# Weight tiles g1 and g2 loaded in two column halves, with a reworked table of landing counts for the weight semaphores

A Trainium2 kernel in raw Bass, reviewed for correctness before it was run.

## The reference

~~~python
import math
import jax, jax.numpy as jnp
from jax import lax
import numpy as np
D_MODEL = 1024
BATCH = 1
SEQ = 256
DEPTH = 1
DEC_BATCH = 8
DEC_SEQ = 1
PAST_LEN = 2048
PAGE_SIZE = 128
N_META = 16
DN_HEADS = 4
DN_DK = 128
DN_DV = 128
DN_QK_W = DN_HEADS * DN_DK
DN_V_W = DN_HEADS * DN_DV
DN_CONV = 4
DN_CHUNK = 64
RW_HEADS = 8
RW_N = 64
RW_W = RW_HEADS * RW_N
RW_W_RANK = 64
RW_A_RANK = 64
RW_G_RANK = 128
PEER_HEADS = 8
PEER_NKEYS = 128
PEER_N = PEER_NKEYS * PEER_NKEYS
PEER_QDIM = 256
PEER_HALF = PEER_QDIM // 2
PEER_TOPK = 16
PEER_BLOCK = 256
NORM_EPS = 1e-6
GN_EPS = 64e-5
N_QKV = 2 * DN_QK_W + DN_V_W
O_Z = N_QKV
O_BETA = O_Z + DN_V_W
O_ALPHA = O_BETA + DN_HEADS
O_RW = O_ALPHA + DN_HEADS
N_RW = 3 * RW_W + RW_W_RANK + RW_A_RANK + RW_G_RANK
O_GATE = O_RW + N_RW
N_IN = O_GATE + 2 * D_MODEL
kernel_name = 'hybrid_deltanet_rwkv7_peer_meta_step'
def rmsnorm(x, g):
    xf = x.astype(jnp.float32)
    y = xf * lax.rsqrt(jnp.mean(xf * xf, -1, keepdims=True) + NORM_EPS) * g.astype(jnp.float32)
    return y.astype(x.dtype)
def l2norm(x):
    xf = x.astype(jnp.float32)
    return xf * lax.rsqrt(jnp.sum(xf * xf, -1, keepdims=True) + 1e-6)
def short_conv(u, buf, w):
    T = u.shape[1]
    up = jnp.concatenate([buf.astype(u.dtype), u], axis=1)
    y = up[:, 0:T] * w[0]
    for j in range(1, DN_CONV):
        y = y + up[:, j:j + T] * w[j]
    return jax.nn.silu(y), up[:, T:]
def dn_step(S, inp):
    q, k, v, g, beta = inp
    S = S * jnp.exp(g)[..., None, None]
    kv = jnp.einsum('bhkv,bhk->bhv', S, k)
    delta = (v - kv) * beta[..., None]
    S = S + k[..., :, None] * delta[..., None, :]
    return S, jnp.einsum('bhkv,bhk->bhv', S, q)
def dn_chunk(S, q, k, v, g, beta):
    L = q.shape[2]
    G = jnp.cumsum(g, -1)
    tri = jnp.tril(jnp.ones((L, L), bool))
    strict = jnp.tril(jnp.ones((L, L), bool), -1)
    decay = jnp.exp(jnp.where(tri, G[..., :, None] - G[..., None, :], -jnp.inf))
    kb = k * beta[..., None]
    A = jnp.where(strict, jnp.einsum('bhik,bhjk->bhij', kb, k) * decay, 0.0) + jnp.eye(L, dtype=q.dtype)
    rhs = jnp.concatenate([v * beta[..., None], kb * jnp.exp(G)[..., None]], -1)
    sol = lax.linalg.triangular_solve(A, rhs, left_side=True, lower=True, unit_diagonal=True)
    u, w = sol[..., :DN_DV], sol[..., DN_DV:]
    v_new = u - jnp.einsum('bhlk,bhkv->bhlv', w, S)
    qk = jnp.where(tri, jnp.einsum('bhik,bhjk->bhij', q, k) * decay, 0.0)
    o = jnp.einsum('bhlk,bhkv->bhlv', q * jnp.exp(G)[..., None], S) + jnp.einsum('bhij,bhjv->bhiv', qk, v_new)
    G_last = G[..., -1:]
    S = S * jnp.exp(G_last)[..., None] + jnp.einsum('bhlk,bhlv->bhkv', k * jnp.exp(G_last - G)[..., None], v_new)
    return S, o
def dn_chunked(S, q, k, v, g, beta, lead):
    B, H, T = g.shape
    S, o_lead = dn_chunk(S, q[:, :, :lead], k[:, :, :lead], v[:, :, :lead], g[:, :, :lead], beta[:, :, :lead])
    nc = (T - lead) // DN_CHUNK
    def split(a):
        a = a[:, :, lead:]
        return jnp.moveaxis(a.reshape((B, H, nc, DN_CHUNK) + a.shape[3:]), 2, 0)
    S, o_rest = lax.scan(lambda s, c: dn_chunk(s, *c), S, tuple(split(a) for a in (q, k, v, g, beta)))
    o_rest = jnp.moveaxis(o_rest, 0, 2).reshape(B, H, nc * DN_CHUNK, DN_DV)
    return S, jnp.concatenate([o_lead, o_rest], axis=2)
def rw_step(S, inp):
    r, w, k, v, a, b = inp
    sa = jnp.einsum('bhvk,bhk->bhv', S, a)
    S = S * w[:, :, None, :] + sa[..., :, None] * b[..., None, :] + v[..., :, None] * k[..., None, :]
    return S, jnp.einsum('bhvk,bhk->bhv', S, r)
def token_mixer(xn, conv_buf, s_dn, shift_buf, s_rw, p, lead):
    B, T, _ = xn.shape
    f32 = jnp.float32
    P = xn @ p['w_in']
    qkv, conv_new = short_conv(P[..., :N_QKV], conv_buf, p['dn_conv_w'])
    q = l2norm(qkv[..., :DN_QK_W].reshape(B, T, DN_HEADS, DN_DK)) * (DN_DK ** -0.5)
    k = l2norm(qkv[..., DN_QK_W:2 * DN_QK_W].reshape(B, T, DN_HEADS, DN_DK))
    v = qkv[..., 2 * DN_QK_W:].reshape(B, T, DN_HEADS, DN_DV).astype(f32)
    beta = jax.nn.sigmoid(P[..., O_BETA:O_ALPHA].astype(f32))
    g = -jnp.exp(p['dn_a_log'].astype(f32)) * jax.nn.softplus(P[..., O_ALPHA:O_RW].astype(f32) + p['dn_dt_bias'])
    S0 = s_dn.astype(f32)
    if lead is None:
        tm = lambda a: jnp.moveaxis(a, 1, 0)
        s_dn_new, o = lax.scan(dn_step, S0, (tm(q), tm(k), tm(v), tm(g), tm(beta)))
        o = jnp.moveaxis(o, 0, 1)
    else:
        hm = lambda a: jnp.moveaxis(a, 2, 1)
        s_dn_new, o = dn_chunked(S0, hm(q), hm(k), hm(v), hm(g), hm(beta), lead)
        o = jnp.moveaxis(o, 1, 2)
    z = P[..., O_Z:O_BETA].reshape(B, T, DN_HEADS, DN_DV).astype(f32)
    o_dn = (rmsnorm(o, p['dn_norm_w']) * jax.nn.silu(z)).reshape(B, T, DN_V_W).astype(xn.dtype)
    prw = P[..., O_RW:O_GATE]
    prev = jnp.concatenate([shift_buf.astype(prw.dtype), prw[:, :-1]], axis=1)
    mix = (prw + (prev - prw) * p['rw_mu']).astype(f32)
    shift_new = prw[:, -1:]
    c0 = 3 * RW_W
    r = mix[..., :RW_W]
    kr = mix[..., RW_W:2 * RW_W]
    vr = mix[..., 2 * RW_W:c0]
    wl = mix[..., c0:c0 + RW_W_RANK]
    al = mix[..., c0 + RW_W_RANK:c0 + RW_W_RANK + RW_A_RANK]
    gl = mix[..., c0 + RW_W_RANK + RW_A_RANK:]
    w_log = -jax.nn.softplus(-(p['rw_w0'] + jnp.tanh(wl) @ p['rw_w2'])) - 0.5
    decay = jnp.exp(-jnp.exp(w_log))
    a = jax.nn.sigmoid(p['rw_a0'] + al @ p['rw_a2'])
    gate = jax.nn.sigmoid(gl) @ p['rw_g2']
    hs = lambda t: t.reshape(B, T, RW_HEADS, RW_N)
    kk = l2norm(hs(kr * p['rw_k_k']))
    kr = kr * (1.0 + (a - 1.0) * p['rw_k_a'])
    r_h, k_h, v_h, a_h, w_h = hs(r), hs(kr), hs(vr), hs(a), hs(decay)
    tm = lambda t: jnp.moveaxis(t, 1, 0)
    s_rw_new, y = lax.scan(rw_step, s_rw.astype(f32), (tm(r_h), tm(w_h), tm(k_h), tm(v_h), tm(-kk), tm(kk * a_h)))
    y = jnp.moveaxis(y, 0, 1)
    mu = jnp.mean(y, -1, keepdims=True)
    var = jnp.mean(jnp.square(y - mu), -1, keepdims=True)
    y = ((y - mu) * lax.rsqrt(var + GN_EPS)).reshape(B, T, RW_W) * p['rw_gn_w'] + p['rw_gn_b']
    bonus = (jnp.sum(r_h * k_h * p['rw_r_k'], -1, keepdims=True) * v_h).reshape(B, T, RW_W)
    o_rw = ((y + bonus) * gate).astype(xn.dtype)
    ga = jax.nn.sigmoid(P[..., O_GATE:O_GATE + D_MODEL])
    gb = jax.nn.sigmoid(P[..., O_GATE + D_MODEL:])
    m = ga * (o_dn @ p['w_up_dn']) + gb * (o_rw @ p['w_up_rw'])
    out = m @ p['w_out']
    return out, (conv_new, s_dn_new.astype(s_dn.dtype), shift_new, s_rw_new.astype(s_rw.dtype))
def peer_ffn(x, wq, keys, u_tab, v_tab):
    M, D = x.shape
    nb = -(-M // PEER_BLOCK)
    xp = jnp.pad(x, ((0, nb * PEER_BLOCK - M), (0, 0))).reshape(nb, PEER_BLOCK, D)
    K = PEER_TOPK
    def block(xb):
        q = (xb @ wq).reshape(PEER_BLOCK, PEER_HEADS, 2, PEER_HALF)
        s = jnp.einsum('thpc,hpnc->thpn', q, keys)
        sv, si = lax.top_k(s, K)
        cand = (sv[:, :, 0, :, None] + sv[:, :, 1, None, :]).reshape(PEER_BLOCK, PEER_HEADS, K * K)
        cidx = (si[:, :, 0, :, None] * PEER_NKEYS + si[:, :, 1, None, :]).reshape(PEER_BLOCK, PEER_HEADS, K * K)
        cv, ci = lax.top_k(cand, K)
        eidx = jnp.take_along_axis(cidx, ci, -1)
        gates = jax.nn.softmax(cv.astype(jnp.float32), -1)
        h = jax.nn.gelu(jnp.einsum('thkd,td->thk', u_tab[eidx], xb).astype(jnp.float32))
        return jnp.einsum('thk,thkd->td', (gates * h).astype(xb.dtype), v_tab[eidx])
    return lax.map(block, xp).reshape(nb * PEER_BLOCK, D)[:M]
def layer(h, states, p, lead):
    conv_buf, s_dn, shift_buf, s_rw = states
    mix, new = token_mixer(rmsnorm(h, p['ln1']), conv_buf, s_dn, shift_buf, s_rw, p, lead)
    h = h + mix.astype(h.dtype)
    B, T, D = h.shape
    f = peer_ffn(rmsnorm(h, p['ln2']).reshape(B * T, D), p['peer_wq'], p['peer_keys'], p['peer_u'], p['peer_v'])
    return h + f.reshape(B, T, D).astype(h.dtype), new
def setup_inputs(seed: int = 0) -> dict:
    key = jax.random.key(seed)
    ks = iter(jax.random.split(key, 48))
    nrm = lambda shape, scale: jax.random.normal(next(ks), shape, jnp.float32) * scale
    L = DEPTH
    d = {}
    d['x_prompt'] = nrm((BATCH, SEQ, D_MODEL), 1.0)
    d['x_sample'] = nrm((DEC_BATCH, DEC_SEQ, D_MODEL), 1.0)
    d['cache_dn_conv'] = nrm((L, DEC_BATCH, DN_CONV - 1, N_QKV), 1.0)
    d['state_dn'] = nrm((L, DEC_BATCH, DN_HEADS, DN_DK, DN_DV), 0.3)
    d['cache_rw_shift'] = nrm((L, DEC_BATCH, 1, N_RW), 1.0)
    d['state_rw'] = nrm((L, DEC_BATCH, RW_HEADS, RW_N, RW_N), 1.0)
    d['meta_tokens'] = nrm((N_META, D_MODEL), 1.0)
    d['ln1'] = 1.0 + nrm((L, D_MODEL), 0.02)
    d['w_in'] = nrm((L, D_MODEL, N_IN), D_MODEL ** -0.5)
    d['dn_conv_w'] = nrm((L, DN_CONV, N_QKV), DN_CONV ** -0.5)
    d['dn_a_log'] = jnp.log(jax.random.uniform(next(ks), (L, DN_HEADS), jnp.float32, 1.0, 16.0))
    dt = jnp.exp(jax.random.uniform(next(ks), (L, DN_HEADS), jnp.float32, math.log(1e-3), math.log(1e-1)))
    d['dn_dt_bias'] = dt + jnp.log(-jnp.expm1(-dt))
    d['dn_norm_w'] = 1.0 + nrm((L, DN_DV), 0.02)
    d['rw_mu'] = jax.random.uniform(next(ks), (L, N_RW), jnp.float32, 0.0, 1.0)
    d['rw_w0'] = jax.random.uniform(next(ks), (L, RW_W), jnp.float32, -6.0, 1.0)
    d['rw_w2'] = nrm((L, RW_W_RANK, RW_W), 0.5 * RW_W_RANK ** -0.5)
    d['rw_a0'] = nrm((L, RW_W), 0.1)
    d['rw_a2'] = nrm((L, RW_A_RANK, RW_W), RW_A_RANK ** -0.5)
    d['rw_g2'] = nrm((L, RW_G_RANK, RW_W), RW_G_RANK ** -0.5)
    d['rw_k_k'] = 0.85 + nrm((L, RW_W), 0.02)
    d['rw_k_a'] = 1.0 + nrm((L, RW_W), 0.02)
    d['rw_r_k'] = nrm((L, RW_HEADS, RW_N), 0.1)
    d['rw_gn_w'] = 1.0 + nrm((L, RW_W), 0.02)
    d['rw_gn_b'] = nrm((L, RW_W), 0.02)
    d['w_up_dn'] = nrm((L, DN_V_W, D_MODEL), DN_V_W ** -0.5)
    d['w_up_rw'] = nrm((L, RW_W, D_MODEL), RW_W ** -0.5)
    d['w_out'] = nrm((L, D_MODEL, D_MODEL), D_MODEL ** -0.5)
    d['ln2'] = 1.0 + nrm((L, D_MODEL), 0.02)
    d['peer_wq'] = nrm((L, D_MODEL, PEER_HEADS * PEER_QDIM), D_MODEL ** -0.5)
    d['peer_keys'] = nrm((L, PEER_HEADS, 2, PEER_NKEYS, PEER_HALF), PEER_HALF ** -0.5)
    d['peer_u'] = nrm((L, PEER_N, D_MODEL), D_MODEL ** -0.5)
    d['peer_v'] = nrm((L, PEER_N, D_MODEL), PEER_HEADS ** -0.5)
    d['ln_f'] = 1.0 + nrm((D_MODEL,), 0.02)
    return d
def reference(x_prompt, x_sample, cache_dn_conv, state_dn, cache_rw_shift, state_rw, meta_tokens, ln1, w_in, dn_conv_w, dn_a_log, dn_dt_bias, dn_norm_w, rw_mu, rw_w0, rw_w2, rw_a0, rw_a2, rw_g2, rw_k_k, rw_k_a, rw_r_k, rw_gn_w, rw_gn_b, w_up_dn, w_up_rw, w_out, ln2, peer_wq, peer_keys, peer_u, peer_v, ln_f):
    Bp = x_prompt.shape[0]
    dt = x_prompt.dtype
    hp = jnp.concatenate([jnp.broadcast_to(meta_tokens.astype(dt), (Bp, N_META, D_MODEL)), x_prompt], axis=1)
    hs = x_sample
    zero_states = (jnp.zeros((Bp, DN_CONV - 1, N_QKV), dt), jnp.zeros((Bp, DN_HEADS, DN_DK, DN_DV), dt),
                   jnp.zeros((Bp, 1, N_RW), dt), jnp.zeros((Bp, RW_HEADS, RW_N, RW_N), dt))
    new_p, new_s = [], []
    for l in range(DEPTH):
        p = dict(ln1=ln1[l], w_in=w_in[l], dn_conv_w=dn_conv_w[l], dn_a_log=dn_a_log[l], dn_dt_bias=dn_dt_bias[l],
                 dn_norm_w=dn_norm_w[l], rw_mu=rw_mu[l], rw_w0=rw_w0[l], rw_w2=rw_w2[l], rw_a0=rw_a0[l],
                 rw_a2=rw_a2[l], rw_g2=rw_g2[l], rw_k_k=rw_k_k[l], rw_k_a=rw_k_a[l], rw_r_k=rw_r_k[l],
                 rw_gn_w=rw_gn_w[l], rw_gn_b=rw_gn_b[l], w_up_dn=w_up_dn[l], w_up_rw=w_up_rw[l], w_out=w_out[l],
                 ln2=ln2[l], peer_wq=peer_wq[l], peer_keys=peer_keys[l], peer_u=peer_u[l], peer_v=peer_v[l])
        hp, st_p = layer(hp, zero_states, p, N_META)
        hs, st_s = layer(hs, (cache_dn_conv[l], state_dn[l], cache_rw_shift[l], state_rw[l]), p, None)
        new_p.append(st_p)
        new_s.append(st_s)
    y_prompt = rmsnorm(hp[:, N_META:], ln_f)
    y_sample = rmsnorm(hs, ln_f)
    p_conv, p_dn, p_shift, p_rw = [jnp.stack(t) for t in zip(*new_p)]
    s_conv, s_dn, s_shift, s_rw = [jnp.stack(t) for t in zip(*new_s)]
    return (y_prompt, y_sample, p_conv, p_dn, p_shift, p_rw, s_conv, s_dn, s_shift, s_rw)
_drawn_inputs = setup_inputs
def setup_inputs(seed=0):
    import zlib
    import numpy as np
    out = dict(_drawn_inputs(seed))
    spreads = {}
    factors = {'rw_k_k': 10.953,
     'rw_k_a': 2.756,
     'rw_gn_w': 3.953,
     'rw_gn_b': 11.059,
     'ln_f': 7.367,
     'dn_norm_w': 6.673,
     'ln2': 3.34}
    for name, (base, spread) in spreads.items():
        noise = np.random.default_rng([zlib.crc32(name.encode()), seed]).standard_normal(out[name].shape)
        drawn = base * np.exp(spread * noise) if base else spread * noise
        out[name] = __import__('jax').numpy.asarray(drawn.astype(out[name].dtype))
    for name, factor in factors.items():
        out[name] = (out[name] * factor).astype(out[name].dtype)
    return out
~~~

## The kernel before

This version passed the check below.

Parts that the change does not touch are left out, as marked.

~~~python
from contextlib import ExitStack
import concourse.bass as bass
from concourse import mybir
F32 = mybir.dt.float32
U32 = mybir.dt.uint32
ALU = mybir.AluOpType
ACT = mybir.ActivationFunctionType
AX = mybir.AxisListType.X
D = 1024
KT = D // 128
SEQ, META, NS = 256, 16, 8
PAD = 16
TC, NCH = 96, 3
NP = TC * NCH
NC = NP + NS
T0 = PAD + META
NX = NC - T0
DH, DK = 4, 128
RH, RN = 8, 64
NQKV, OZ, OBETA, ORW, NRW = 1536, 1536, 2048, 2056, 1792
OGATE = ORW + NRW
PH, PK, PT = 8, 128, 16
SLOT = 4096
NCAND = 54
PAIRS = [(0, 1, 16), (1, 1, 8), (2, 2, 5), (4, 4, 3), (8, 8, 1)]
LEVELS = 6
EDEC = float(2.718281828459045 ** -0.5)
GELU_C = 0.7978845608028654
NEG = -3.0e38
PAR = [("ln1", 8), ("conv", 48), ("mu", 14), ("w0", 4), ("a0", 4), ("k_k", 4), ("k_a", 4), ("r_k", 4),
       ("gn_w", 4), ("gn_b", 4), ("dn_norm", 1)]
PAR_AT = {name: sum(n for _, n in PAR[:i]) for i, (name, _) in enumerate(PAR)}
PAR_ROWS = sum(n for _, n in PAR)
class Steps:
    def __init__(self, eng, sem, base=0):
        self.eng, self.sem, self.n, self.base = eng, sem, 0, base
    def __call__(self, instruction):
        instruction.then_inc(self.sem, 1)
        self.n += 1
    def sync(self, lag=0):
        if self.n > lag:
            self.eng.wait_ge(self.sem, self.base + self.n - lag)
class Signal:
    def __init__(self, sem, before):
        self.sem, self.before = sem, before
    def at(self, n):
        return self.before + n
def series(sem, *counts):
    return [Signal(sem, sum(counts[:i])) for i in range(len(counts))]
def hybrid_step(nc, x_prompt, x_sample, cache_dn_conv, state_dn, cache_rw_shift, state_rw, meta_tokens, ln1, w_in,
                dn_conv_w, dn_a_log, dn_dt_bias, dn_norm_w, rw_mu, rw_w0, rw_w2, rw_a0, rw_a2, rw_g2, rw_k_k,
                rw_k_a, rw_r_k, rw_gn_w, rw_gn_b, w_up_dn, w_up_rw, w_out, ln2, peer_wq, peer_keys, peer_u,
                peer_v, ln_f, y_prompt, y_sample, p_conv, p_dn, p_shift, p_rw, s_conv, s_dn, s_shift, s_rw):
    with ExitStack() as ctx:
        sb_all = ctx.enter_context(nc.sbuf_tensor("sb_all", [128, 52900], F32))
        bank = [ctx.enter_context(nc.psum_tensor(f"bank{i}", [128, 512], F32)) for i in range(4)]
        bank45 = ctx.enter_context(nc.psum_tensor("bank45", [128, 1024], F32))
        bank67 = ctx.enter_context(nc.psum_tensor("bank67", [128, 1024], F32))
        bank += [bank45[:, 0:512], bank45[:, 512:1024], bank67[:, 0:512], bank67[:, 512:1024]]
        def sem(name):
            return ctx.enter_context(nc.semaphore(name))
        def view(at, *shape):
# ... lines 63 to 68 left out
            if len(shape) == 3:
                v = v.rearrange("p (a b c) -> p a b c", a=shape[0], b=shape[1])
            return v
        def psv(b, n, *shape, at=0):
            size = 1
# ... lines 74 to 78 left out
            if len(shape) == 3:
                v = v.rearrange("p (a b c) -> p a b c", a=shape[0], b=shape[1])
            return v
        def row(v, n, *shape):
            return v.unsqueeze(len(v.shape)).broadcast_to([n, *shape])
        at = [0]
        def take(n):
            at[0] += n
            return at[0] - n
        W = take(3 * SLOT)
        wslot = [view(W + i * SLOT, KT, 512) for i in range(3)]
        ident = view(take(128), 128)
        ones = view(take(128), 128)
# ... lines 92 to 94 left out
        LV = take((LEVELS + 1) * TC)
# ... lines 96 to 118 left out
        XN = take(KT * NC)
        xnT = view(XN, KT, NC)
        A, B, C, E, G, H = take(3652), take(4158), take(4144), take(4736), take(4608), take(2368)
        I1, I2, I3, I4, T = take(2304), take(1536), take(1536), take(1152), take(4608)
        X = take(776)
# ... lines 124 to 148 left out
        def gates(n):
            return view(G + 12 * NP + n * NX if n < 4 else A + (n - 4) * NX if n < 12 else
                        (E + 4096, E + 4096 + NX, LV + 512, X + 512)[n - 12], NX)
        v_rw, b_rw, k_rw = view(T, 3, 512), view(T + 1536, 3, 512), view(T + 3072, 3, 512)
        qkv = view(C, 12, NC)
        sqb = view(B, 8, NC)
        rnb = view(E, 8, NC)
        gbc = view(I3, 12, 128)
        dec, edec, dst = view(A, 12, TC), view(A + 1152, 12, TC), view(A + 2304, 12, TC)
        qkh = view(I1, 8, NP)
        k_dn, v_dn = view(I2, 3, 512), view(I3, 3, 512)
        qkd = view(I4, 12, TC)
        bT = view(E, 12, TC)
        xx = view(E + 1152, 12, TC)
        yy = view(E + 2304, 12, TC)
        xT = view(B, 36, TC)
        akT, rbT, rkT = (view(W + SLOT + i * 2304, 24, TC) for i in range(3))
        S = A + 8 * NX
        s_dn_p = view(S, 512)
        s_rw_p = view(S + 1024, 4, 128)
        r_buf, u_buf, o_buf = view(S + 512, 512), view(G + 8 * NP, 512), view(G + 8 * NP + 512, 512)
        r_bufw, u_bufw = view(W + SLOT + 3 * 2304, 512), view(W + SLOT + 3 * 2304 + 512, 512)
        odn, orw = view(C, 4, NC), view(C + 4 * NC, 4, NC)
        sq_o, on_o = view(C + 8 * NC, 512), view(C + 8 * NC + 512, 512)
        yw_o, sqw_o = view(LV, 512), view(X, 512)
        items = []
        def item(name, source, slot, width=512):
            use = sum(1 for i in items if i[2] == slot)
            items.append((name, source, slot, width, use))
        def wcols(w, lo, n):
            return w[0].rearrange("(k p) n -> p k n", p=128)[:, :, lo:lo + n]
        for name, lo, n, slot in (("r", ORW, 512, 0), ("kr", ORW + 512, 512, 1), ("vr", ORW + 1024, 512, 2),
                                  ("wag", ORW + 1536, 256, 0), ("q", 0, 512, 1), ("k", 512, 512, 2),
                                  ("v", 1024, 512, 0), ("z", OZ, 512, 0), ("g0", OGATE, 512, 0),
                                  ("g1", OGATE + 512, 512, 0), ("g2", OGATE + 1024, 512, 0),
                                  ("g3", OGATE + 1536, 512, 0)):
            item(name, wcols(w_in, lo, n), slot, n)
        item("uprw", w_up_rw[0].rearrange("(k p) n -> p k n", p=128), 1)
        item("updn", w_up_dn[0].rearrange("(k p) n -> p k n", p=128), 2)
        item("out0", wcols(w_out, 0, 512), 0)
        item("out1", wcols(w_out, 512, 512), 1)
        for i in range(4):
            item(f"wq{i}", wcols(peer_wq, 512 * i, 512), (2, 0, 2, 2)[i])
        place = {i[0]: i for i in items}
        w_landed = [sem(f"w_landed{i}") for i in range(3)]
        x_in = sem("x_in")
        small_in = sem("small_in")
        par_in = sem("par_in")
        consts = sem("consts")
        pool_step = sem("pool_step")
        vec_step = sem("vec_step")
        act_step = sem("act_step")
        rs_ready = sem("rs_ready")
        xs_ready = sem("xs_ready")
        xT_t = sem("xT_t")
        xT_done = sem("xT_done")
        par2_ready = sem("par2_ready")
        proj_ready = sem("proj_ready")
        proj_used = sem("proj_used")
        out_dma = sem("out_dma")
        shift_sent = sem("shift_sent")
        conv_sent = sem("conv_sent")
        mix_ready = sem("mix_ready")
        kk0_ready = sem("kk0_ready")
        bonus_in = sem("bonus_in")
        bonus_done = sem("bonus_done")
        cum_ready = sem("cum_ready")
        rw_vec_ready = sem("rw_vec_ready")
        conv_done = sem("conv_done")
        qk_done = sem("qk_done")
        ln_done = sem("ln_done")
        g_ready = sem("g_ready")
        gb_in = sem("gb_in")
        dec_in = sem("dec_in")
        dec_ready = sem("dec_ready")
        kq_used = sem("kq_used")
        rwm_used = sem("rwm_used")
        inv_y = sem("inv_y")
        inv_y_used = sem("inv_y_used")
        inv_z = sem("inv_z")
        inv_z_used = sem("inv_z_used")
        inv_x = sem("inv_x")
        inv_x_used = sem("inv_x_used")
        inv_first = sem("inv_first")
        inv_c = sem("inv_c")
        rwb_ready = sem("rwb_ready")
        rwb_used = sem("rwb_used")
        dn_r = sem("dn_r")
        dn_r_done = sem("dn_r_done")
# ... lines 238 to 360 left out
        def tiny(*shape):
# ... lines 362 to 365 left out
            assert small[0] <= T + 4608
            return view(small[0] - n, *shape)
        curm = tiny(2, 128)
        best = tiny(2, PT)
# ... lines 370 to 373 left out
        gexp, gsum, hdot, wgt = tiny(4, PT), tiny(4, 1), tiny(2, PT), tiny(2, PT)
        g1, g2 = tiny(PT), tiny(PT)
        selh, sel = tiny(16, 8), tiny(8)
        key_i = ctx.enter_context(nc.sbuf_tensor("key_i", [128, 2 * PT], U32))
        pos_i = ctx.enter_context(nc.sbuf_tensor("pos_i", [128, PT], U32))
        idx = ctx.enter_context(nc.sbuf_tensor("idx", [128, 4 * PT], U32))
# ... lines 380 to 439 left out
        UNITS, LAG = 17, PT + PT // 2
        NSLOT = 16 * PT + PT // 2
        BY_DVE = range(15 * PT + 8, 16 * PT)
        TILES = ((0, 8 * PT), (8 * PT, 15 * PT + 8), (16 * PT, NSLOT))
        def unit_slots(u):
            return PT if u < 16 else PT // 2
        QUERY_AT = {1: (2, 0), 3: (2, 1), 5: (2, 2), 7: (2, 3), 15: (3, 0), 21: (3, 1), 27: (3, 2), 33: (3, 3)}
        SCORE_AT = {11: 2, 39: 3}
        def score_bank(n):
            return 1 if n == 0 else 4 + n % 2
        def weighed(i):
            return i - sum(k < i for k in BY_DVE)
        def gather(pool, ring, landed, table, i):
            c = PT * (i // PT % 4) + i % PT
            pool.indirect_dma_start(ring[i % 8], None, table[0],
                                    bass.IndirectOffsetOnAxis(ap=idx[:, c:c + 1], axis=0)).then_inc(landed[i % 8], 16)
        def sample_rwkv(pool, step):
            g = nc.gpsimd
            pool.wait_ge(svp_in, 16 * 16)
            pool.wait_ge(strw_in, 32)
            def over_v(x):
                return svp[:, x, :].unsqueeze(1).broadcast_to([128, 16, 64])
            def over_k(x):
                return row(x, 128, 16, 64)
            def summed(out):
                n = 32
                while n > 1:
                    step(g.tensor_tensor(prod[:, :, 0:n], prod[:, :, 0:n], prod[:, :, n:2 * n], ALU.add))
                    step.sync()
                    n //= 2
                return g.tensor_tensor(out, prod[:, :, 0], prod[:, :, 1], ALU.add)
            step(g.tensor_copy(vhalf[0:64], svp[0:64, 3, 0:32]))
            step.sync()
# ... lines 473 to 497 left out
        def pool_peer(pool, step):
# ... lines 499 to 508 left out
            for i in range(NSLOT + LAG):
# ... lines 510 to 517 left out
                if i >= LAG:
                    if i - LAG == 4:
                        pool.wait_ge(query_ready, 12)
                    if i - LAG - 8 in BY_DVE:
                        pool.wait_ge(v_added, i - LAG - 8 - BY_DVE[0] + 1)
                    elif i - LAG >= 8:
                        pool.wait_ge(v_free, weighed(i - LAG - 8) + 1)
                    gather(pool, vring, v_in, peer_v, i - LAG)
        def pe_rest(pe, mm, project):
# ... lines 527 to 555 left out
            for n in range(16):
                name, src = (("uprw", orw), ("updn", odn))[n // 8]
                if n % 8 == 0:
                    slot = wait_w(pe, name)
                    w = wslot[slot].rearrange("p k n -> p (k n)").rearrange("p (k n) -> p k n", k=4)
                if n == 2:
                    sample_tokens()
# ... lines 563 to 569 left out
                for k in range(4):
                    ins = mm(psv(n % 4, 128, NX), w[:, k, f * 128:f * 128 + 128], src[:, k, T0:NC], start=k == 0, stop=k == 3)
                ins.then_inc(up_ready, 1)
                if n >= 8:
                    outer_product(n - 8)
            def project_out(n):
                i, half = n // 2, n % 2
                slot = wait_w(pe, f"out{half}")
                rows, cols = (128, slice(128 * i, 128 * i + 128)) if i < 2 else (NS, slice(SEQ, SEQ + NS))
                for k in range(KT):
                    ins = mm(psv(n, rows, 512), mm_[:, k, cols], wslot[slot][:, k, :], start=k == 0, stop=k == KT - 1)
                ins.then_inc(h_ready, 1)
            def turn(i, n, b):
# ... lines 583 to 589 left out
            def query(hp, q, cols, m, out):
                slot = wait_w(pe, f"wq{hp}")
                if m >= 2:
                    pe.wait_ge(query_used.sem, query_used.at(m - 1))
                for k in range(KT):
                    ins = mm(out, wslot[slot][:, k, 128 * q:128 * q + 128], xn2T[:, k, cols],
                             start=k == 0, stop=k == KT - 1)
                ins.then_inc(query_ready, 1)
            def queries(hp, cols, m, place):
                for q in range(4):
                    query(hp, q, cols, m + q, place(q))
                pe.wait_ge(query_used.sem, query_used.at(m + 4))
            def query_all(hp, q):
# ... lines 603 to 655 left out
        def act_rest(act, step, fn, evacuate):
# ... lines 657 to 680 left out
            def softmax_exp(u):
                act.wait_ge(cv_ready, u + 1)
                fn(gexp[:, u % 4, :], cv[:, u % 2, :], ACT.Exp, bias=ncv0[:, u % 2:u % 2 + 1],
                   accum_out=gsum[:, u % 4, :]).then_inc(gexp_ready, 1)
            def query_out(hp, q, cols, m, src):
                if hp >= 2:
                    act.wait_ge(score, 3 * hp - 3)
                act.wait_ge(query_ready, m + 1)
                fn(qT[:, hp % 2, q, cols], src).then_inc(query_used.sem, 1)
            def queried(hp, cols, m, place):
                for q in range(4):
                    query_out(hp, q, cols, m + q, place(q))
            def queried_all(hp, q):
                query_out(hp, q, slice(0, NX), 4 * hp + 4 + q, psv(2 + q % 2, 128, NX))
            def scored(hp, i):
                n = 3 * hp + i
                act.wait_ge(score, n + 1)
                if i < 2:
                    dst = sc_all[:, 8 * i + 2 * hp:8 * i + 2 * hp + 2, :].rearrange("p u n -> p (u n)")
                else:
                    dst = ssc[0:NS, 512 * hp:512 * hp + 512]
                fn(dst, psv(score_bank(n), 128 if i < 2 else NS, 512)).then_inc(score_used, 1)
            def pair_scored(hp):
                for i in range(3):
                    scored(hp, i)
            def gelu(u):
                act.wait_ge(gelu_in, u + 1)
                fn(g2, g1, ACT.Tanh, scale=GELU_C).then_inc(tanh_ready, 1)
            def final_root(i):
                n = 128 if i < 2 else NS
# ... lines 711 to 713 left out
                fn(rs[0:n, i:i + 1], ss[0:n, i:i + 1], ACT.Sqrt, scale=1.0 / D, bias=eps[0:n, 0:1]).then_inc(froot, 1)
            def place_x(b, src):
                for half in range(2):
                    fn(psv(b + half, 128, 512), src[:, 512 * half:512 * half + 512]).then_inc(x_ready, 1)
            row_root(0, 128)
            act.wait_ge(consts, 2)
# ... lines 720 to 740 left out
            for u in range(UNITS):
                act.wait_ge(w_ready, u + 1)
                for j in range(unit_slots(u)):
                    i = PT * u + j
                    if i not in BY_DVE:
                        if i >= 8:
                            act.wait_ge(v_free, weighed(i) - 7)
                        out, src = (diag[:, j % 8, :], ident) if u < 16 else (diag[:, j % 8, 0:NS], sel)
                        fn(out, src, scale=wgt[:, u % 2, j:j + 1]).then_inc(diag_ready, 1)
                    if i - 4 in QUERY_AT:
                        queried_all(*QUERY_AT[i - 4])
# ... lines 752 to 768 left out
        def vec_rest(dve, step, v, tt, ts, stt, pc):
# ... lines 770 to 856 left out
            NTOP = 31
            def topk(u):
                k = Steps(dve, topk_step, u * NTOP)
                src = sc_all[:, u, :].rearrange("p (x n) -> p x n", x=2)
                c, q = PT * (u % 4), u % 2
                if u == 16:
# ... lines 863 to 869 left out
                for x in range(2):
                    k(v.max(best[:, x, 0:8], src[:, x, :]))
                k.sync()
                for x in range(2):
                    k(v.match_replace(curm[:, x, :], best[:, x, 0:8], src[:, x, :], NEG))
                    k(v.max_index(key_i[:, PT * x:PT * x + 8], best[:, x, 0:8], src[:, x, :]))
                k.sync()
                for x in range(2):
# ... lines 878 to 921 left out
            NGELU = 5
# ... lines 923 to 931 left out
            def weights(u):
                m, q = unit_slots(u), u % 2
                h, a, b = hdot[:, q, 0:m], g1[:, 0:m], g2[:, 0:m]
                k = Steps(dve, gelu_step, u * NGELU)
                if u >= 2:
# ... lines 937 to 974 left out
            residual(0)
            residual(1)
            norm(0, 128)
            dve.wait_ge(consts, 2)
            step(v.tensor_reduce(sel, selh.rearrange("p h b -> p b h"), AX, ALU.add))
            residual(2)
            topk(0)
            residual(3)
            topk(1)
            norm(1, 128)
            residual(4)
            residual(5)
            dots(0, 0, 2)
            norm(2, NS)
            dots(0, 2, PT)
            weights(0)
            dots(1, 0, PT // 2)
            topk(2)
            dots(1, PT // 2, PT)
            for u in range(1, UNITS):
                if u > 1:
                    dots(u, 0, unit_slots(u))
                weights(u)
                if u == 9:
                    final_sum(0)
                if u + 2 < UNITS:
                    topk(u + 2)
                if u == 9:
                    final(0)
            for i in BY_DVE:
                dve.wait_ge(v_in[i % 8], 16 * (i // 8 + 1))
                dve.wait_ge(w_ready, 16)
                if i > BY_DVE[0]:
                    dve.wait_ge(v_added, i - BY_DVE[0])
                stt(htok[:, 1, :], vring[i % 8], wgt[:, 1, i % PT:i % PT + 1], htok[:, 1, :],
                    ALU.mult, ALU.add).then_inc(v_added, 1)
            dve.wait_ge(v_added, len(BY_DVE))
            final_sum(1)
            final(1)
            final_sum(2)
            final(2)
        TILE_ROWS = [128, 128, NS + META]
        def ccols(c):
            return slice(c * TC, (c + 1) * TC)
        def wait_w(eng, name):
            _, _, slot, _, use = place[name]
            eng.wait_ge(w_landed[slot], 16 * (use + 1))
            return slot
        freed, tiles = {}, 0
        for name, _, _, width, _ in items:
            if name == "uprw":
                break
            tiles += width // 128
            freed[name] = (proj_ready, tiles)
        freed.update(uprw=(up_ready, 8), updn=(up_ready, 16), out0=(h_ready, 5), out1=(h_ready, 6),
                     wq0=(query_ready, 8), wq1=(query_ready, 12), wq2=(query_ready, 16))
        FILL = [(name, f) for name in ("g1", "g2") for f in range(4)]
        block = ctx.enter_context(nc.Block())
        @block.sync
        def _(sp):
            sp.dma_start(xtok[:, 0, :], x_prompt[0, 0:128]).then_inc(x_in, 16)
            sp.dma_start(xtok[:, 1, :], x_prompt[0, 128:256]).then_inc(x_in, 16)
            sp.dma_start(xtok[0:NS, 2, :], x_sample[:, 0]).then_inc(x_in, 16)
            sp.dma_start(xtok[NS:NS + META, 2, :], meta_tokens).then_inc(x_in, 16)
            srcs = {"ln1": ln1, "mu": rw_mu, "w0": rw_w0, "a0": rw_a0, "k_k": rw_k_k, "k_a": rw_k_a, "gn_w": rw_gn_w,
                    "gn_b": rw_gn_b, "dn_norm": dn_norm_w}
            for name, n in PAR:
                if name == "conv":
                    src = dn_conv_w[0].rearrange("j (f p) -> (j f) p", p=128)
                elif name == "r_k":
                    src = rw_r_k[0].rearrange("(f a) n -> f (a n)", a=2)
                else:
                    src = srcs[name][0].rearrange("(f p) -> f p", p=128)
                sp.dma_start(parrow[PAR_AT[name]:PAR_AT[name] + n, :], src).then_inc(par_in, 16)
            sp.dma_start(cconv[0:24, :], cache_dn_conv[0].rearrange("b j n -> (b j) n")).then_inc(small_in, 16)
            sp.dma_start(cshift[0:8, :], cache_rw_shift[0, :, 0]).then_inc(small_in, 16)
            for n, (name, src, slot, width, use) in enumerate(items):
                if name == "g2":
                    emit_sample_rwkv_in(sp)
                if name == "uprw":
                    sp.wait_ge(inv_z_used, 18 * 3)
                    emit_states_in(sp, range(DH))
                    emit_sample_rwkv_out(sp)
                    sp.wait_ge(rw_y, NCH)
                if use > 0:
                    before = [i[0] for i in items if i[2] == slot][use - 1]
                    sp.wait_ge(*freed[before])
                if name in ("updn", "uprw"):
                    dst = wslot[slot].rearrange("p k n -> p (k n)").rearrange("p (k n) -> p k n", k=4)
                else:
                    dst = wslot[slot][:, :, 0:width]
                sp.dma_start(dst, src).then_inc(w_landed[slot], 16)
                if n == 0:
                    sp.dma_start(lora[0:64, :], rw_w2[0]).then_inc(small_in, 16)
                    sp.dma_start(lora[64:128, :], rw_a2[0]).then_inc(small_in, 16)
                    sp.dma_start(g2w, rw_g2[0]).then_inc(small_in, 16)
                    sp.dma_start(dtb, dn_dt_bias.broadcast_to([128, 4])).then_inc(small_in, 16)
                    sp.dma_start(alog, dn_a_log.broadcast_to([128, 4])).then_inc(small_in, 16)
                    sp.dma_start(wba, wcols(w_in, OBETA, 8)).then_inc(small_in, 16)
                if name == "v":
                    sp.wait_ge(shift_ready.sem, shift_ready.at(4))
                    sp.dma_start(p_shift[0], shift_out[0:1, :]).then_inc(shift_sent, 16)
                    sp.dma_start(s_shift[0, :, 0], shift_out[1:9, :]).then_inc(shift_sent, 16)
                    sp.dma_start(s_conv[0, :, 0:2], cache_dn_conv[0, :, 1:3]).then_inc(out_dma, 16)
                    sp.wait_ge(conv_ready.sem, conv_ready.at(3))
                    sp.dma_start(p_conv[0, 0], conv_out[0:3, :]).then_inc(conv_sent, 16)
                    sp.dma_start(s_conv[0, :, 2], conv_out[3:11, :]).then_inc(conv_sent, 16)
                if name == "uprw":
                    emit_x_again(sp)
                if name == "updn":
                    sp.wait_ge(proj_ready, 46)
                    sp.dma_start(keysT, peer_keys[0].rearrange("h s n c -> n (h s) c")).then_inc(keys_in, 16)
                if name == "updn":
                    emit_state_outputs(sp)
                if name == "out1":
                    emit_norm_rows(sp)
                    emit_sample_states(sp)
            emit_peer_io(sp)
        @block.gpsimd
        def _(pool):
            step = Steps(pool, pool_step)
            for t, v in ((ones, 1.0), (ident, 0.0), (halves, 0.0), (incl, 1.0), (strict, 1.0),
                         (level, 0.0), (reset, 1.0), (ba, 0.0), (prw[:, :, 0:1 + PAD], 0.0),
                         (pre[:, :, 0:3 + PAD], 0.0), (xnT[:, :, 0:PAD], 0.0)):
                step(nc.gpsimd.memset(t, v))
            step(nc.gpsimd.memset(eps[:, 0:1], 1e-6))
            step(nc.gpsimd.memset(eps[:, 1:2], DK * 1e-6))
            step(nc.gpsimd.memset(eps[:, 2:3], 64e-5))
            step.sync()
            step(nc.gpsimd.affine_select(out=ident, in_=ident, pattern=[[-1, 128]], compare_op=ALU.not_equal,
                                         fill=1.0, base=0, channel_multiplier=1))
            step.sync()
            step(nc.gpsimd.memset(halves[0:64, 0:64], 1.0))
            step.sync()
# ... lines 1109 to 1139 left out
        def _(pe):
            def mm(out, lhsT, rhs, start=True, stop=True, **kw):
                return nc.tensor.matmul(out, lhsT, rhs, start=start, stop=stop, **kw)
            pe.wait_ge(consts, 1)
            for i, n in enumerate(TILE_ROWS):
# ... lines 1145 to 1164 left out
            def project(name, first=PAD, banks=0, part=(0, 4)):
                slot = wait_w(pe, name)
                for f in range(part[0], min(part[1], place[name][3] // 128)):
                    b = banks + tile[0] % 4
                    if tile[0] >= 4:
                        pe.wait_ge(proj_used, tile[0] - 3)
                    for k in range(KT):
                        ins = mm(psv(b, 128, NC - first), wslot[slot][:, k, f * 128:(f + 1) * 128], xnT[:, k, first:NC],
                                 start=k == 0, stop=k == KT - 1)
                    ins.then_inc(proj_ready, 1)
# ... lines 1175 to 1250 left out
                if n >= 2:
                    pe.wait_ge(tok_ready.sem, tok_ready.at(n - 1))
                c, kv = n // 2, n % 2
                for f in range(4):
                    ins = nc.tensor.transpose(psv(6 + kv, TC, 128, at=128 * f), qkv[:, 4 + 4 * kv + f, ccols(c)], ident)
                ins.then_inc(tok_t.sem, 1)
            pe.wait_ge(tok_ready.sem, tok_ready.at(6))
            pe.wait_ge(rw_vec_ready, 1)
            for n in range(6):
                if n >= 2:
                    pe.wait_ge(prw_ready.sem, prw_ready.at(n - 1))
                c, src = n // 2, (bb, kb)[n % 2]
                for f in range(4):
                    ins = nc.tensor.transpose(psv(6 + n % 2, TC, 128, at=128 * f), src[:, f, ccols(c)], ident)
                ins.then_inc(prw_t.sem, 1)
            def rw_matrix(b, src, g, c, par):
                for s in range(2):
                    f = 2 * g + s
                    rows = slice(64 * par, 64 * par + 64)
                    ins = mm(psv(b, TC, 2, TC, at=2 * TC * s), src[rows, f, ccols(c)], ar[rows, f, :, ccols(c)])
                return ins
            pe.wait_ge(kq_used, 6)
            for n in range(12):
                if n >= 6:
                    pe.wait_ge(rwm_used, n - 5)
                rw_matrix(n % 6, kb, n // 6, n % 6 // 2, n % 2).then_inc(rwm_ready.sem, 1)
                if n >= 6:
                    x = n - 6
                    if x == 0:
                        pe.wait_ge(prw_ready.sem, prw_ready.at(6))
                        pe.wait_ge(kqp_ready, 1)
                    if x >= 2:
                        pe.wait_ge(svt_ready.sem, svt_ready.at(x - 1))
                    for f in range(4):
                        ins = nc.tensor.transpose(psv(6 + x % 2, NS, 128, at=128 * f), sv[:, x, f, :], ident)
                    ins.then_inc(svt_t, 1)
            pe.wait_ge(rwm_used, 12)
            pe.wait_ge(svt_ready.sem, svt_ready.at(6))
            mm(psv(7, 128, 32), ones, sdv[:, 2, :]).then_inc(kq_sum.sem, 1)
            fill = FILL[:]
            def fill_half(half):
                if not fill:
                    return
                name, f = fill[0]
                slot = wait_w(pe, name)
                t = tile[0]
                if half == 0:
                    pe.wait_ge(proj_used, t - 1)
                    if t % 2 == 1:
                        pe.wait_ge(kq_copied, 1)
                for k in range(4 * half, 4 * half + 4):
                    ins = mm(psv(6 + t % 2, 128, NX), wslot[slot][:, k, f * 128:(f + 1) * 128], xnT[:, k, T0:NC],
                             start=k == 0, stop=k == KT - 1)
                if half == 1:
                    ins.then_inc(proj_ready, 1)
                    tile[0] += 1
                    fill.pop(0)
            for g in range(3):
                if g > 0:
                    for n in range(6):
                        pe.wait_ge(inv_z_used, 18 * g)
                        rw_matrix(n, bb, g - 1, n // 2, n % 2).then_inc(rwb_ready, 1)
                    pe.wait_ge(rwb_used, 6 * g)
                for l in range(LEVELS + 1):
                    for s in range(3):
                        n = (g * LEVELS + l - 1) * 3 + s
                        if l >= 1:
                            pe.wait_ge(inv_c, g * LEVELS + l)
                            pe.wait_ge(inv_x_used, (g * LEVELS + l - 1) * 3 + s + 1)
                            for q in range(4):
                                m = 4 * s + q
                                ins = mm(psv(s, TC, TC, at=TC * q), ct[0:TC, m, :], xx[0:TC, m, :])
                            ins.then_inc(inv_y, 1)
                    for s in range(3):
                        n = (g * LEVELS + l - 1) * 3 + s
                        if l >= 1:
                            pe.wait_ge(inv_y_used, n + 1)
                            for q in range(4):
                                m = 4 * s + q
                                ins = mm(psv(3 + s, TC, TC, at=TC * q), yy[0:TC, m, :], xT[0:TC, 12 * g + m, :])
                            ins.then_inc(inv_z, 1)
                    if 1 <= l < LEVELS:
                        fill_half(0)
                    for s in range(3):
                        n = (g * LEVELS + l - 1) * 3 + s
                        if l < LEVELS:
                            nx = (g * LEVELS + l) * 3 + s
                            if l == 0:
                                pe.wait_ge(inv_first, g + 1)
# ... lines 1340 to 1349 left out
            def gate_tile(f, b):
                slot = wait_w(pe, "g3")
                for k in range(KT):
                    ins = mm(psv(b, 128, NX), wslot[slot][:, k, f * 128:(f + 1) * 128], xnT[:, k, T0:NC],
                             start=k == 0, stop=k == KT - 1)
                ins.then_inc(proj_ready, 1)
            def xTm(m):
                return xT[0:TC, m, :]
            def of_head(h, c):
                return 12 * (h // 4) + 4 * c + h % 4
            def state_in(c):
                for f in range(4):
                    fs = slice(128 * f, 128 * f + 128)
                    mm(psv(7, 128, 128, at=128 * f), k_rw[0:TC, c, fs], v_rw[0:TC, c, fs], start=f == 0, stop=False)
            def right_side(c):
                for h in range(RH):
                    ins = mm(psv(4, TC, 64, at=64 * h), akT[0:TC, of_head(h, c), :], v_rw[0:TC, c, 64 * h:64 * h + 64],
                             start=h == 0, stop=c == 0 and h == RH - 1)
                return ins
            def turn_dn(c, b):
                pe.wait_ge(dn_on, c + 1)
# ... lines 1371 to 1467 left out
        def _(act):
            step = Steps(act, act_step)
            def fn(out, in_, func=ACT.Copy, **kw):
                return nc.scalar.activation(out, in_, func, **kw)
            act.wait_ge(x_in, 64)
            act.wait_ge(consts, 1)
# ... lines 1474 to 1506 left out
            for n in range(12):
# ... lines 1508 to 1510 left out
                if n < 4:
                    ins = fn(ld[:, f, :], p, ACT.Sigmoid, bias=par[:, PAR_AT["w0"] + f:PAR_AT["w0"] + f + 1])
                elif n < 8:
                    ins = fn(aa[:, f, :], p, ACT.Sigmoid, bias=par[:, PAR_AT["a0"] + f:PAR_AT["a0"] + f + 1])
                else:
# ... lines 1516 to 1665 left out
        def _(dve):
# ... lines 1667 to 1669 left out
            def pc(name, f=0, n=1):
                return par[:, PAR_AT[name] + f:PAR_AT[name] + f + n]
            for i, n in enumerate(TILE_ROWS):
                dve.wait_ge(rs_ready, i + 1)
# ... lines 1674 to 1679 left out
            for i in range(3):
                for half in range(2):
# ... lines 1682 to 1685 left out
                    for a, b in moves:
                        src = psv(2 * i + half, 128, 4, 128)[:, :, a]
                        n = a.stop - a.start
                        tt(xnT[:, ks, b], src, row(pc("ln1", 4 * half, 4), 128, 4, n), ALU.mult).then_inc(xT_done, 1)
            dve.wait_ge(par2_ready, 1)
            for f in range(14):
# ... lines 1692 to 1783 left out
            eye = ident[0:NS, 0:NS].unsqueeze(1).broadcast_to([NS, 4, NS])
            for i, src in enumerate((gt, bt)):
                ins = tt(gbs8[0:NS, 32 * i:32 * i + 32].rearrange("p (h b) -> p h b", h=4), row(src[0:NS, 3, :], NS, 4, NS),
                         eye, ALU.mult)
                if i == 0:
# ... lines 1789 to 1812 left out
            for c in range(NCH):
                e = edec[:, 4 * c:4 * c + 4, :]
                step(tt(qkh[:, 0:4, ccols(c)], qkv[:, 0:4, ccols(c)], e, ALU.mult))
                step(tt(qkh[:, 4:8, ccols(c)], qkv[:, 4:8, ccols(c)], e, ALU.mult))
            step(tt(dst[0:TC], dec[0:TC], strict[0:TC].unsqueeze(1).broadcast_to([TC, 12, TC]), ALU.mult))
            step.sync()
            tt(dec[0:TC], dec[0:TC], incl[0:TC].unsqueeze(1).broadcast_to([TC, 12, TC]), ALU.mult).then_inc(dec_ready, 1)
            dve.wait_ge(dec_ready, 1)
            for n in range(6):
# ... lines 1822 to 1824 left out
                for s in range(2):
                    h = 2 * hp + s
                    step(stt(bT[0:TC, 4 * c + h, :], p[:, s, 1, :], bt[0:TC, c, h:h + 1], dst[0:TC, 4 * c + h, :],
                             ALU.mult, ALU.mult))
                hs = slice(4 * c + 2 * hp, 4 * c + 2 * hp + 2)
                tt(qkd[0:TC, hs, :], p[:, :, 0, :], dec[0:TC, hs, :], ALU.mult).then_inc(kq_used, 1)
            tt(sdv[:, 2, :].rearrange("p (h b) -> p h b", h=4), sd[:, 0:4, :], sd[:, 4:8, :], ALU.mult).then_inc(kqp_ready, 1)
            def pair(base, g, n):
                m = 12 * g + 4 * (n // 2) + n % 2
                return base[0:TC, m:m + 3:2, :]
            m_incl = incl[0:TC].unsqueeze(1).broadcast_to([TC, 2, TC])
            m_strict = strict[0:TC].unsqueeze(1).broadcast_to([TC, 2, TC])
# ... lines 1837 to 1965 left out
_INS = ["x_prompt", "x_sample", "cache_dn_conv", "state_dn", "cache_rw_shift", "state_rw", "meta_tokens", "ln1", "w_in",
# ... lines 1967 to 1969 left out
_OUTS = [(1, 256, 1024), (8, 1, 1024), (1, 1, 3, 1536), (1, 1, 4, 128, 128), (1, 1, 1, 1792), (1, 1, 8, 64, 64),
         (1, 8, 3, 1536), (1, 8, 4, 128, 128), (1, 8, 1, 1792), (1, 8, 8, 64, 64)]
def kernel(**inputs):
# ... lines 1973 to 1978 left out
    for name in _INS:
        a = _np.ascontiguousarray(inputs[name])
        arrays[f"in_{name}"] = a
        args.append(nc.dram_tensor(f"in_{name}", a.shape, _mybir.dt.from_np(a.dtype), kind="ExternalInput").ap())
    for i, shape in enumerate(_OUTS):
        args.append(nc.dram_tensor(f"out_{i}", shape, _mybir.dt.float32, kind="ExternalOutput").ap())
    hybrid_step(nc, *args)
    r = _run(nc, [arrays], core_ids=[0])
    return tuple(r.results[0][f"out_{i}"] for i in range(len(_OUTS)))
~~~

## The change

Slot 0 of the weight ring is reloaded for g1 and g2, whose tiles the tensor engine multiplies in between its work on the triangular inverses, and each reload used to wait for the whole previous tile to be consumed. The change splits these two loads by columns, so the first 256 columns are fetched as soon as the previous tile's first two column blocks have been multiplied, and the rest follows when the last two are done. The first half signals on `w_landed[1]`, which is idle at that point, so the two halves in flight never share a semaphore. A `landed` table replaces the count that was derived from the slot's use number.

~~~diff
--- before.py
+++ after.py
@@ -189,8 +189,16 @@
         item("out1", wcols(w_out, 512, 512), 1)
         for i in range(4):
             item(f"wq{i}", wcols(peer_wq, 512 * i, 512), (2, 0, 2, 2)[i])
         place = {i[0]: i for i in items}
+        IN_HALVES = ("g1", "g2")
+        landed, count = {}, [0, 0, 0]
+        for i in items:
+            count[i[2]] += 1
+            landed[i[0], 1] = i[2], 16 * count[i[2]]
+            if i[0] in IN_HALVES:
+                count[1] += 1
+                landed[i[0], 0] = 1, 16 * count[1]
         w_landed = [sem(f"w_landed{i}") for i in range(3)]
         x_in = sem("x_in")
         small_in = sem("small_in")
         par_in = sem("par_in")
@@ -1015,12 +1023,12 @@
             final(2)
         TILE_ROWS = [128, 128, NS + META]
         def ccols(c):
             return slice(c * TC, (c + 1) * TC)
-        def wait_w(eng, name):
-            _, _, slot, _, use = place[name]
-            eng.wait_ge(w_landed[slot], 16 * (use + 1))
-            return slot
+        def wait_w(eng, name, half=1):
+            signal, n = landed[name, half]
+            eng.wait_ge(w_landed[signal], n)
+            return place[name][2]
         freed, tiles = {}, 0
         for name, _, _, width, _ in items:
             if name == "uprw":
                 break
@@ -1057,11 +1065,16 @@
                     emit_sample_rwkv_out(sp)
                     sp.wait_ge(rw_y, NCH)
                 if use > 0:
                     before = [i[0] for i in items if i[2] == slot][use - 1]
+                    if name in IN_HALVES:
+                        sp.wait_ge(freed[before][0], freed[before][1] - 2)
+                        sp.dma_start(wslot[slot][:, :, 0:256], src[:, :, 0:256]).then_inc(w_landed[1], 16)
                     sp.wait_ge(*freed[before])
                 if name in ("updn", "uprw"):
                     dst = wslot[slot].rearrange("p k n -> p (k n)").rearrange("p (k n) -> p k n", k=4)
+                elif name in IN_HALVES:
+                    dst, src = wslot[slot][:, :, 256:512], src[:, :, 256:512]
                 else:
                     dst = wslot[slot][:, :, 0:width]
                 sp.dma_start(dst, src).then_inc(w_landed[slot], 16)
                 if n == 0:
@@ -1291,9 +1304,11 @@
             def fill_half(half):
                 if not fill:
                     return
                 name, f = fill[0]
-                slot = wait_w(pe, name)
+                slot = wait_w(pe, name, 0)
+                if f >= 2:
+                    wait_w(pe, name)
                 t = tile[0]
                 if half == 0:
                     pe.wait_ge(proj_used, t - 1)
                     if t % 2 == 1:
~~~

## The check

The check is the build for the chip, then a run in the instruction-level simulator with its race detector on. The run must end, and the outputs must be finite and agree with the reference within bounds. The ways it can end:

A. it passes
B. a data race: two accesses to the same memory (SBUF, PSUM or DRAM) that nothing orders, a PSUM bank conflict among them
C. a semaphore race: a wait that different increments can meet, or an increment or clear that is not ordered with a wait and can change what the wait sees
D. deadlock or hang: instructions wait on each other for ever, whether the build finds the cycle, the simulator stops, or the run times out
E. NaN or inf turns up in an output or on the way
F. wrong values: finite, but they differ from the reference by more than the check allows
G. a read of memory that was never written or still holds another tile's data, or an access out of bounds
H. the build refuses the kernel: no space, an operand or instruction that the hardware rules do not allow, or a check of the builder such as low-precision accumulation
I. the chip stops the program with an error

## The review, before the run

**Landing counts.** The increments of `w_landed[1]`, in SP's issue order, are kr 16, q 32, g1 first half 48, g2 first half 64, uprw 80, out1 96. The `landed` loop walks `items` in the same order and gives exactly these numbers. `w_landed[0]` runs r 16, wag 32, v 48, z 64, g0 80, g1 second half 96, g2 second half 112, g3 128, out0 144, wq1 160. `w_landed[2]` is unchanged. `wait_w` still returns `place[name][2]`, so g1 and g2 read slot 0 although the first half signals on index 1.

**When the first half may overwrite slot 0.** The cumulative `proj_ready` counts are z 30, g0 34, g1 38, g2 42. For g1 the new wait is `freed[before][1] - 2` = 32, which is g0's f = 0 and 1, columns 0:256. This is exactly what `wslot[slot][:, :, 0:256]` overwrites. The second half waits for 34. For g2 the waits are 36 and 38. `project` and `fill_half` both take f in ascending order, and the increment sits on the last matmul of a tile, so the count means the reads are over.

**Reads before landing.** `fill_half` always waits for half 0, and for f >= 2 also for half 1. Columns `f * 128:(f + 1) * 128` with f = 0, 1 lie inside 0:256. No tile crosses the border.

**Semaphore sharing, the main risk.** Two DMAs in flight on one semaphore would make a wait for the first alone ambiguous.
- g1 first half on index 1 follows `proj_ready` 32, long after PE waited for q's 32.
- g2 first half follows `proj_ready` 36, which PE reaches only after it waited for 48.
- uprw follows g3 in SP's stream. g3 waits for 42, which PE reaches only after it waited for 64.
- On index 0, g2's second half waits for 38, behind PE's wait for 96. g3 waits for 42, behind the wait for 112.

At most one increment batch per semaphore is therefore outstanding. The DMA page of the Trainium skill warns of precisely this sharing, and giving the halves separate semaphores avoids it.

**Write after write.** g1's first half follows g0's landing (80, waited by PE before tile 31). Each g2 half follows the matching g1 half through PE. g3's full-width load follows both g2 halves.

**Concurrent access to disjoint columns.** DMA writes 0:256 while PE reads 256:512 of g0, and later the reverse. The regions interleave with a row step of 512 floats but share no bytes. Only a detector that compared bounding ranges would object.

**Deadlock.** SP waits for 32 before 34, and for 36 before 38. PE needs only half 0 for f = 0, 1, and that DMA precedes SP's wait for the second pair. PE's f = 2 needs the second half, whose release depends only on the previous tile. `emit_sample_rwkv_in(sp)` stands before g2's waits as before. The eight fills fit into 3 × 5 levels.

**Python and shapes.** `src` is sliced for the first half before it is rebound for the second. Both sides are [128, 8, 256] in the same dtype. `freed[before][0]` is a plain semaphore. `use` still counts items per slot, so `before` is unaffected by the halves. The leaked `i` and the names `landed` and `count` matter only if a part left out reassigns or reads them; `gather` has its own `landed` parameter.

**Numerics.** The same matmuls run in the same order on the same bytes.

**Least trusted place.** The borrowed `w_landed[1]`: a wait on it in the omitted lines that bypasses `wait_w` would now be 32 short for uprw or out1. All visible waits go through `wait_w`. A g0 projection taken out of column order in the omitted PE lines would also break the -2, but nothing shown suggests one.

Chances: A 0.89, B 0.04, C 0.03, D 0.01, E 0.003, F 0.01, G 0.005, H 0.01, I 0.002.

Forecast: A

## The result

The version passed the check. It also gave the right result on a Trainium2 chip.

## An earlier try

An earlier version of this change failed with a semaphore race:

~~~text
SemaphoreRace: PE (I-3202) waits for semaphore $100 w_landed0 >= 96, which can be met by SP (I-98) (incremented it to 96) and also by SP (I-100) (incremented it to 112): on hardware the wait may pass after either.
~~~

From that version to this one:

~~~diff
--- before.py
+++ after.py
@@ -187,23 +187,23 @@
         item("updn", w_up_dn[0].rearrange("(k p) n -> p k n", p=128), 2)
         item("out0", wcols(w_out, 0, 512), 0)
         item("out1", wcols(w_out, 512, 512), 1)
         for i in range(4):
             item(f"wq{i}", wcols(peer_wq, 512 * i, 512), (2, 0, 2, 2)[i])
         place = {i[0]: i for i in items}
         IN_HALVES = ("g1", "g2")
         landed, count = {}, [0, 0, 0]
         for i in items:
+            count[i[2]] += 1
+            landed[i[0], 1] = i[2], 16 * count[i[2]]
             if i[0] in IN_HALVES:
-                landed[i[0], 0] = 16 * (count[i[2]] + 1)
-                count[i[2]] += 1
-            count[i[2]] += 1
-            landed[i[0], 1] = 16 * count[i[2]]
+                count[1] += 1
+                landed[i[0], 0] = 1, 16 * count[1]
         w_landed = [sem(f"w_landed{i}") for i in range(3)]
         x_in = sem("x_in")
         small_in = sem("small_in")
         par_in = sem("par_in")
         consts = sem("consts")
         pool_step = sem("pool_step")
         vec_step = sem("vec_step")
         act_step = sem("act_step")
         rs_ready = sem("rs_ready")
@@ -1019,21 +1019,21 @@
             dve.wait_ge(v_added, len(BY_DVE))
             final_sum(1)
             final(1)
             final_sum(2)
             final(2)
         TILE_ROWS = [128, 128, NS + META]
         def ccols(c):
             return slice(c * TC, (c + 1) * TC)
         def wait_w(eng, name, half=1):
-            slot = place[name][2]
-            eng.wait_ge(w_landed[slot], landed[name, half])
-            return slot
+            signal, n = landed[name, half]
+            eng.wait_ge(w_landed[signal], n)
+            return place[name][2]
         freed, tiles = {}, 0
         for name, _, _, width, _ in items:
             if name == "uprw":
                 break
             tiles += width // 128
             freed[name] = (proj_ready, tiles)
         freed.update(uprw=(up_ready, 8), updn=(up_ready, 16), out0=(h_ready, 5), out1=(h_ready, 6),
                      wq0=(query_ready, 8), wq1=(query_ready, 12), wq2=(query_ready, 16))
         FILL = [(name, f) for name in ("g1", "g2") for f in range(4)]
@@ -1062,19 +1062,19 @@
                 if name == "uprw":
                     sp.wait_ge(inv_z_used, 18 * 3)
                     emit_states_in(sp, range(DH))
                     emit_sample_rwkv_out(sp)
                     sp.wait_ge(rw_y, NCH)
                 if use > 0:
                     before = [i[0] for i in items if i[2] == slot][use - 1]
                     if name in IN_HALVES:
                         sp.wait_ge(freed[before][0], freed[before][1] - 2)
-                        sp.dma_start(wslot[slot][:, :, 0:256], src[:, :, 0:256]).then_inc(w_landed[slot], 16)
+                        sp.dma_start(wslot[slot][:, :, 0:256], src[:, :, 0:256]).then_inc(w_landed[1], 16)
                     sp.wait_ge(*freed[before])
                 if name in ("updn", "uprw"):
                     dst = wslot[slot].rearrange("p k n -> p (k n)").rearrange("p (k n) -> p k n", k=4)
                 elif name in IN_HALVES:
                     dst, src = wslot[slot][:, :, 256:512], src[:, :, 256:512]
                 else:
                     dst = wslot[slot][:, :, 0:width]
                 sp.dma_start(dst, src).then_inc(w_landed[slot], 16)
                 if n == 0:
@@ -1299,19 +1299,21 @@
                     ins.then_inc(svt_t, 1)
             pe.wait_ge(rwm_used, 12)
             pe.wait_ge(svt_ready.sem, svt_ready.at(6))
             mm(psv(7, 128, 32), ones, sdv[:, 2, :]).then_inc(kq_sum.sem, 1)
             fill = FILL[:]
             def fill_half(half):
                 if not fill:
                     return
                 name, f = fill[0]
-                slot = wait_w(pe, name, f // 2)
+                slot = wait_w(pe, name, 0)
+                if f >= 2:
+                    wait_w(pe, name)
                 t = tile[0]
                 if half == 0:
                     pe.wait_ge(proj_used, t - 1)
                     if t % 2 == 1:
                         pe.wait_ge(kq_copied, 1)
                 for k in range(4 * half, 4 * half + 4):
                     ins = mm(psv(6 + t % 2, 128, NX), wslot[slot][:, k, f * 128:(f + 1) * 128], xnT[:, k, T0:NC],
                              start=k == 0, stop=k == KT - 1)
                 if half == 1:
~~~

## Which parts matter

Each of these was run through the same check:

- the change without its part at lines 1061 to 1061 (from `sp.wait_ge(*freed[before])`) of the kernel before: deadlocked ("DeadlockException: Deadlock detected! / simulate(): machine quiescent with 32 timeline(s) still parked — deadlock: /   core 0 I-120: parked on SemWait { wait: SyncWait { sync_type: semaphore, id: 115, ant_name: Some("proj_ready"), wait_mode: sem_ge_imm, wait_value: Some(38), wait_reg: None }, receive_overhead_ns: 0 }")
- the change without its part at lines 1295 to 1295 (from `slot = wait_w(pe, name)`) of the kernel before: passed the check

## Why

The version passes because no wait on a weight semaphore can be met first by a later DMA, and no column block is overwritten before its last matmul. The earlier try shows which of the two was hard.

**Two halves, two semaphores.** In the earlier try both halves of g1 signalled on `w_landed[0]`, raising it to 96 and then 112. SP issues the first half after `proj_ready` 32 and the second after 34. Both counts come from g0's tiles, which PE finishes before its first wait for g1. So nothing held the second half behind PE's wait for 96, and both DMAs could be in flight at once. The tool said so: "waits for semaphore $100 w_landed0 >= 96, which can be met by SP (I-98) (incremented it to 96) and also by SP (I-100) (incremented it to 112)". The page "DMA: Bandwidth & Descriptors" of the Trainium skill gives the reason: a DMA's 16 increments come from engines that finish independently, so early ones of a later DMA can fill an earlier count.

Now `.then_inc(w_landed[1], 16)` carries the first half. Its 48 follows q's 32, and SP issues it only after `proj_ready` 32, which PE reaches after it waited for q. The next batch, g2's first half to 64, waits for `proj_ready` 36. That is g1's second tile, done only after PE waited for 48. uprw's 80 stands behind g3 and thus behind `proj_ready` 42. On index 0, g1's second half reaches 96. g2's second half waits for 38, which lies behind PE's wait for 96.

**A wait that is repeated.** `slot = wait_w(pe, name, 0)` runs for every tile, so PE waits for 48 again at f = 2 and 3, when g2's first half may be in flight. PE has already passed 48 by then, so the repeat orders nothing new. The check accepted it.

**Overwriting slot 0.** `freed[before][1] - 2` is 32 for g1. Those are the tiles that read columns 0:256. A 3 in place of the 2 would let the load overwrite columns 128:256 while they may still be read (not run).

**The count table must match the DMAs.** The run without the three lines at 1061 keeps the table but drops the first-half DMA. In code order, SP passes g1's wait for 34, sends the second half, and parks at g2's wait for `proj_ready` 38; uprw stands later. PE, at g1's first fill, waits for `w_landed[1]` 48 before the tiles that would bring 38. Only uprw's DMA could now raise that count to 48, and it stands behind SP's parked wait. The tool printed one parked wait (`Some("proj_ready")`, `Some(38)`) without naming its engine; that it is SP's, and the PE side, follow from the code.

**What is not settled.** With the part in `fill_half` left out, PE waits only for the second half on index 0, nothing waits for 48 by itself, and the check still passed. So the half-0 wait is not shown to be needed for correctness here. One reading is that both halves span 128 partitions and all 16 engines, and a semaphore write lands after every earlier write of its engine. Whether the checker reasons so, no run shows. Nor is any speed shown.

## On a chip

This version also gave the right result on a Trainium2 chip, which does not by itself rule out a fault that needs another timing. The variant without the half-0 wait was shown only in the check; the DMA page of the Trainium skill says that DMAs on one queue are not ordered by the queue, so its pass there should not be read as permission to drop the wait.

## The review in hindsight

The forecast was right. The deciding step was the walk through "Semaphore sharing, the main risk", which put each increment batch that it lists behind a `proj_ready` count that PE reaches only after its earlier wait. The earlier try failed on just that point, with both halves on `w_landed[0]`.

One gap is real. The review wrote "g2 first half follows `proj_ready` 36, which PE reaches only after it waited for 48" and stopped there. `fill_half` repeats `wait_w(pe, name, 0)` for f = 2 and 3, when the batch to 64 may already be in flight. The repeat is harmless because the same engine has passed 48 before, but that had to be said.

The deadlock paragraph held as well. It rested on the first-half DMA preceding SP's wait for the second pair, and the run without that DMA hung at g2's wait, `proj_ready` 38.

## What to carry to other kernels

When one load is split into two DMAs, ask whether the second can be issued before the consumer has waited for the first. If so, and both can be in flight at once, give them different semaphores; right cumulative counts on one semaphore are then not enough for a wait on the first alone, as the earlier try showed. Where a semaphore is borrowed from another slot, list all its increments in issue order and put each next batch behind the consumer's earlier wait. Keep the count table and the DMAs in step: a count with no DMA behind it ended in a deadlock here.
